# A change to a kernel

A Trainium2 kernel in raw Bass. Each change is traced through the code before it is run; then its result is given, and at the end why.

## The inputs

From the reference program:

~~~python
D_MODEL = 2048
BATCH = 1
SEQ = 1024
DEPTH = 1
DEC_BATCH = 8
DEC_SEQ = 16
PAST_LEN = 512
CHUNK = 64
QBLOCK = 128
D_ATTN = D_MODEL // 2
D_CONV = D_MODEL - D_ATTN
N_HEADS = 8
HEAD_DIM = D_ATTN // N_HEADS
N_KV_HEADS = 2
KV_GROUP = N_HEADS // N_KV_HEADS
KV_DIM = N_KV_HEADS * HEAD_DIM
N_IDX_HEADS = 16
IDX_DIM = 64
TOPK_MAX = 256
CONV_WIDTH = 3
RMS_EPS = 1e-6
SPLIT_SIZES = (D_ATTN, KV_DIM, KV_DIM, D_ATTN, N_IDX_HEADS * IDX_DIM, IDX_DIM, N_IDX_HEADS,
               D_CONV, D_CONV, D_CONV, D_CONV)
D_PROJ = 3 * D_ATTN + 2 * KV_DIM + N_IDX_HEADS * IDX_DIM + IDX_DIM + N_IDX_HEADS + D_CONV * 3
kernel_name = "hybrid_dsa_shortconv_stream_step"
_drawn_inputs = setup_inputs
def setup_inputs(seed: int = 0) -> dict:
    key = jax.random.key(seed)
    ks = jax.random.split(key, 12)
    f32 = jnp.float32
    return {
        "x_prompt": jax.random.normal(ks[0], (BATCH, SEQ, D_MODEL), f32),
        "x_sample": jax.random.normal(ks[1], (DEC_BATCH, DEC_SEQ, D_MODEL), f32),
        "cache_k": jax.random.normal(ks[2], (DEPTH, DEC_BATCH, PAST_LEN, N_KV_HEADS, HEAD_DIM), f32),
        "cache_v": jax.random.normal(ks[3], (DEPTH, DEC_BATCH, PAST_LEN, N_KV_HEADS, HEAD_DIM), f32),
        "cache_idx_k": jax.random.normal(ks[4], (DEPTH, DEC_BATCH, PAST_LEN, IDX_DIM), f32),
        "state_conv": jax.random.normal(ks[5], (DEPTH, DEC_BATCH, CONV_WIDTH - 1, D_CONV), f32),
        "g_pre": 1.0 + 0.05 * jax.random.normal(ks[6], (DEPTH, D_MODEL), f32),
        "w_in": jax.random.normal(ks[7], (DEPTH, D_MODEL, D_PROJ), f32) * D_MODEL ** -0.5,
        "w_conv": jax.random.normal(ks[8], (DEPTH, CONV_WIDTH, D_CONV), f32) * CONV_WIDTH ** -0.5,
        "w_out": jax.random.normal(ks[9], (DEPTH, D_MODEL, D_MODEL), f32) * D_MODEL ** -0.5,
        "g_post": 1.0 + 0.05 * jax.random.normal(ks[10], (DEPTH, D_MODEL), f32),
    }
def setup_inputs(seed=0):
    import zlib
    import numpy as np
    out = dict(_drawn_inputs(seed))
    spreads = {}
    factors = {}
    for name, (base, spread) in spreads.items():
        noise = np.random.default_rng([zlib.crc32(name.encode()), seed]).standard_normal(out[name].shape)
        drawn = base * np.exp(spread * noise) if base else spread * noise
        out[name] = __import__('jax').numpy.asarray(drawn.astype(out[name].dtype))
    for name, factor in factors.items():
        out[name] = (out[name] * factor).astype(out[name].dtype)
    return out
~~~

## The kernel

This version passes the check below. Parts that the changes do not touch are left out, as marked.

~~~python
from contextlib import ExitStack
import concourse.bass as bass
from concourse import mybir
F32 = mybir.dt.float32
F32R = mybir.dt.float32r
BF16 = mybir.dt.bfloat16
ALU = mybir.AluOpType
ACT = mybir.ActivationFunctionType
AX_X = mybir.AxisListType.X
P = 128
D = 2048
KT = D // P
SEQ, NB, NS = 1024, 8, 16
PAST = 512
T_A, T_B = 512 + NB * NS, 512
# ... lines 16 to 19 left out
HD, IH, ID = 128, 16, 64
TOPK = 256
KEYS_S = PAST + NS
HALF_S = KEYS_S // 2
TOPK_S = min(TOPK, KEYS_S // 4)
# ... lines 25 to 127 left out
def bank_table():
    uses = [(-4, 0.6, "kiwi", 0), (-4, 0.6, "kiwi", 1)]
    for p in range(NPAIR):
        t = PAIR_OPS * p
        ends = (6.5, 6.9, 6.6, 6.8, 7.2, 7.3, 7.9) if p == 1 else (2.6, 4.8, 3.6, 4.6, 5.6, 6.5, 7.4)
        uses += [(t + i, t + end, p, i) for i, end in enumerate(ends)]
# ... lines 134 to 136 left out
    free, last, bank, after = [-9.0] * 8, [None] * 8, {}, {}
    for start, end, *name in sorted(uses, key=lambda x: x[0]):
# ... lines 139 to 141 left out
        free[at], last[at] = end, tuple(name)
# ... lines 143 to 172 left out
def index_steps(b):
    out = [("QI", b, 0)]
    for hp in range(IH // 2):
        out += [("HEAD", b, hp)]
        if hp == 2:
# ... lines 178 to 184 stand in the diff
    for b in blocks:
        out += [("S", b, kv, h) for h in range(4)] + [("NRM", b, kv), ("PT", b, kv, 0)]
        if b != blocks[-1]:
            out += [("QQ", b + 1, kv)]
        out += [("PT", b, kv, j) for j in range(1, b + 1)] + [("ZZ", b, kv)]
    return out
def stream_softmax_steps():
    out = [("QQS",), ("KS", 0)]
    for b in range(NB):
        out += [("SS", b)] + ([("VT", b - 1)] if b else []) + ([("KS", b + 1)] if b + 1 < NB else []) + [("PS", b), ("VS", b)]
    return out + [("VT", NB - 1), ("ZS",)]
# ... lines 196 to 202 left out
SPILLED_BY = {"IK": ("kiwi", 0), "QI": ("qi", 7), "QS": ("qi", 7), "KK": ("k", 1), "VV": ("v", 1), "QQS": ("ga", 7),
              "FIN": ("o", KT - 1)}
def spilled_at(step):
    kind = step[0]
    source = ("ga", 3 + 4 * step[2]) if kind == "QQ" else SPILLED_BY.get(kind)
    if source is None:
# ... lines 209 to 217 left out
    kind = TILES[n - 1][1]
# ... lines 219 to 223 left out
def placement():
# ... lines 225 to 227 left out
    SLOT, HOP, LAND, SLACK = 1.37, 0.15, 4.5, 2.0
    def last(*kinds):
        return max([done[s][2] for s in done if s[0] in kinds], default=0.0)
    def end(step):
        return done[step][2] if step in done else 0.0
    def selected(b):
        rounds = round_steps(b)
        return end(rounds[-1]) if rounds[-1] in done else 1e9
    def landed(step):
        kind = step[0]
        if kind in ("IK", "KK"):
            return last("IK", "VV", "ZS") + LAND
        if kind == "VV":
            return end(("KK",) + step[1:]) + LAND
        if kind == "QI":
            return last("QI", "QQ", "SS") + LAND
        if kind == "QQ":
            mask = end(("CHUNKS", step[1])) if step[1] < 2 else selected(step[1])
# ... lines 246 to 251 left out
        if kind == "SS":
            return max(last("VS", "ZZ"), end(("KS", step[1])), end(("QQS",))) + LAND
        if kind == "IKS":
            return end(("IKS", step[1] - 2)) + LAND
        return LAND
    def ready(step):
        kind = step[0]
        if kind in SPILLED_BY or kind in ("QQ", "IKS", "SS", "KS"):
# ... lines 260 to 263 left out
        if kind == "HEAD":
            _, b, hp = step
            need = [last("IK"), end(("QI", b, hp // 4)), end(("HEAD", b, hp - 1)) - 0.5, last("ZZ", "VT", "SEL")]
            older = BLOCKS.index(b) - 2
            if hp == 0 and older >= 0:
                need.append(selected(BLOCKS[older]))
# ... lines 270 to 277 stand in the diff
            recent = sorted(done[s][1] for s in done if s[0] == "S")[-2:]
            return max(last("QQ"), last("KK"), last("ZZ", "VT", "HEAD", "ISCS"), recent[0] - 1.0 if len(recent) > 1 else 0)
        if kind == "PT":
            _, b, kv, j = step
            return max(end(("VV", group_of(b), kv)), end(("NRM", b, kv)) if j == 0 else end(("PT", b, kv, j - 1)) - 0.5)
        if kind == "ZZ":
            return last("PT")
        if kind == "PS":
            return max(end(("SS", step[1])), last("VT"))
# ... lines 287 to 293 left out
    def round_time(step):
        w = KEYS_S if step[1] == "s" else P * (step[1] + 1)
        return 0.45 + 0.00208 * w + (1.0 if step == round_steps(step[1])[-1] else 0)
    def run(step):
        nonlocal pe, act, dve
        kind = step[0]
        n = P * (step[1] + 1) if kind in ("HEAD", "S", "NRM", "QQ", "PT") else 0
        if kind == "HEAD":
            for _ in range(2):
                pe += 2 * (max(n, 256) / 2400 + 0.05)
                act = max(act, pe + HOP) + 0.16 + n * 0.00083
                dve = max(dve, act + HOP) + 0.25 + n * 0.00104
        elif kind == "S":
            pe += 3 * (max(n, 256) / 2400 + 0.05)
            dve = max(dve, pe + HOP) + 0.6 + n * 0.00105
# ... lines 309 to 313 left out
        elif kind == "PT":
            pe += 0.6
            act = max(act, pe + HOP) + 0.62
            if step[3]:
                pe = max(pe, end(("PT",) + step[1:3] + (step[3] - 1,))) + 0.75
            dve = max(dve, act + HOP) + 0.72
        elif kind == "ZZ":
            pe += 0.75
            dve = max(dve, pe + HOP) + 0.72
        elif kind == "HS":
            pe += 0.65
# ... lines 325 to 332 stand in the diff
            act = max(act, dve + HOP) + 0.95
            dve = max(dve, act + HOP) + 0.75
        elif kind == "PS":
            pe += 0.75
            act = max(act, pe + HOP) + 0.9
        elif kind == "VS":
            pe += 1.3
            act = max(act, pe + HOP) + 0.35
        elif kind == "VT":
            pe += 0.15
            dve = max(dve, pe + HOP) + 0.32
        elif kind == "TK":
            dve += round_time(step)
        elif kind in ("IK", "KK", "VV"):
            w = 512 if step[1] == "A" else 1024
            act = max(act, now) + 0.2 + w * 0.00085
            dve = max(dve, act + HOP) + (0.2 + w * 0.00105) * 1.5
        elif kind in ("QI", "QQ", "IKS", "QS"):
            a, d = {"QI": (1.1, 1.3), "QQ": (0.65, 0.9), "IKS": (0.65, 1.5), "QS": (1.9, 2.7)}[kind]
            act = max(act, now) + a
            dve = max(dve, act + HOP) + d
        elif kind in ("CHUNKS", "ISCS"):
            dve = max(dve, now) + 0.7
        done[step] = (pe, act, dve) if kind not in ("ZS", "KS", "QQS") else (pe, pe, pe)
    def rounds_until(time, slot):
        nonlocal picks
        while picks < len(SELECTED):
            step = SELECTED[picks]
            opened = ("ISCS",) if step[1] == "s" else ("HEAD", step[1], IH // 2 - 1)
# ... lines 362 to 385 left out
    for i, step in enumerate([("RMS", 0)] + [("FIN", i) for i in range(4)]):
        side.setdefault(late + 3 * (i > 0) + 16 * max(i - 1, 0), []).append(step)
    for i, step in enumerate([("RMS", 1)] + [("FIN", i) for i in range(4, 7)]):
# ... lines 389 to 401 left out
LOADING = ("IK", "QI", "QS", "IKS", "KK", "VV", "QQ", "QQS", "KS", "SS", "FIN")
def released_by(step):
    kind, n = step[0], NTH[step]
# ... lines 405 to 410 left out
    if kind in ("IK", "KK"):
# ... lines 412 to 424 left out
    if kind == "IKS":
# ... lines 426 to 451 left out
def build(nc, x_prompt, x_sample, x_a, x_b, cache_k, cache_v, cache_idx_k, state_conv, g_pre, w_in, w_conv, w_out, g_post,
# ... lines 453 to 467 left out
    with ExitStack() as ctx:
        def semaphores(names):
            return tuple(ctx.enter_context(nc.semaphore(name)) for name in names.split())
        def semaphore_ring(name, k):
            return [ctx.enter_context(nc.semaphore(f"{name}{i}")) for i in range(k)]
        (sem_w_hi, sem_w_lo, sem_gemm, sem_passed, sem_nat_pe, sem_nat_cp, sem_nat_sq, sem_o_cp, sem_o_pe,
         sem_cg_rdy, sem_hc_rdy,
         sem_gb_silu, sem_gb_used, sem_const, sem_wcv_ld, sem_st_ld, sem_g_ld) = semaphores(
            "w_hi w_lo gemm passed nat_pe nat_cp nat_sq o_cp o_pe "
            "cg_rdy hc_rdy gb_silu gb_used const wcv_ld st_ld g_ld")
        (sem_x_ssq, sem_x_ms, sem_x_rt, sem_x_dg, sem_rs_pe, sem_rs_cp, sem_x_sc, sem_x_sum, sem_x_hi, sem_x_lo,
         sem_x_s2, sem_xb_n, sem_xb_hi, sem_xb_lo, sem_gt_ld, sem_cs_out, sem_z_hi, sem_z_lo, sem_z5_ld, sem_z5_hi,
         sem_z5_lo) = semaphores(
            "x_ssq x_ms x_rt x_dg rs_pe rs_cp x_sc x_sum x_hi x_lo x_s2 xb_n xb_hi xb_lo gt_ld cs_out z_hi z_lo "
            "z5_ld z5_hi z5_lo")
        (sem_wsum, sem_cmb, sem_evc, sem_kw_cp, sem_kw_rdy, sem_kw_out, sem_ga_sc, sem_gb_sc) = semaphores(
            "wsum cmb evc kw_cp kw_rdy kw_out ga_sc gb_sc")
        (sem_ik_ld, sem_ik_hi, sem_ik_lo, sem_qi_ld, sem_qi_hi, sem_qi_lo, sem_head_pe, sem_relu, sem_isum, sem_mask,
# ... lines 486 to 492 stand in the diff
            "z_dve")
        (sem_z_out, sem_qqs_ld, sem_ss_pe, sem_ss_max, sem_ss_nb, sem_ss_exp, sem_ss_norm,
         sem_ps_tr, sem_ps_cp, sem_pvs_pe, sem_vs_cp, sem_vt_pe, sem_vs_dve, sem_zs_out) = semaphores(
            "z_out qqs_ld ss_pe ss_max ss_nb ss_exp ss_norm ps_tr ps_cp pvs_pe vs_cp vt_pe vs_dve zs_out")
        (sem_o_ms, sem_o_rt, sem_fin, sem_fin_out, sem_dve_chain, sem_pool_chain) = semaphores(
# ... lines 498 to 513 left out
        def sb(name, shape, dt=F32, stack=ctx):
            return stack.enter_context(nc.sbuf_tensor(name, shape, dt))
# ... lines 516 to 523 left out
        c_us = conv[:, 2440:2440 + NB * 18].rearrange("p (b t) -> p b t", b=NB)
# ... lines 525 to 527 left out
            by_x = (r < 8) + len([x for x in range(KT) if x % XB == r])
            by_a = len([x for x in range(KT) if x % ZA == r]) if g else 0
            place = conv[:, 512 * r:512 * (r + 1)] if r < 6 else z_more[r - 6]
            return place, sem_a_ld[r], 16 * (by_x + by_a + k // (4 if g else ZA) + 1)
        x_nat = [conv[:, 1024 * i:1024 * (i + 1)] for i in range(3)]
        nat = sb("nat", [P, 5, P])
        o_junk = [nat[:, 2 * u:2 * u + 2].rearrange("p i d -> p (i d)").bitcast(BF16) for u in range(2)]
        kw = nat[:].rearrange("p i d -> p (i d)")
        gbc = sb("gbc", [P, D])
        x_sum = [gbc[:, 640 * i:640 * (i + 1)].rearrange("p (k t) -> p k t", k=CHUNK) for i in range(3)]
        diag, ones = gbc[:, 0:640], gbc[:, 640:768]
        xb_slot = ([conv[:, 512 * i:512 * (i + 1)] for i in range(6)] + [gbc[:, 512 * i:512 * (i + 1)] for i in range(3)]
                   + [nat[:].rearrange("p i d -> p (i d)")[:, 0:512]])
        rs_b = gbc[:, 1536:2048]
        rs_a = sb("rs_a", [P, T_A])
        z_more = [w_sum[:, 0:4].rearrange("p k e -> p (k e)"), w_sum[:, 4:8].rearrange("p k e -> p (k e)"), rs_a[:, 0:512],
                  kw[:, 0:512]]
        g_t = sb("g_t", [P, KT])
# ... lines 546 to 552 stand in the diff
        cs_s = sb("cs_s", [P, 8, 2 * NB])
        u_prev = sb("u_prev", [P, 8, 2])
        top8 = sb("top8", [P, 8])
        zs_rows = sb("zs_rows", [P, P])
        o_ssq = sb("o_ssq", [P, 5, PAIRS])
# ... lines 558 to 574 left out
        F = sb("F", [P, 4096], F32, attention)
# ... lines 576 to 587 left out
        pt_hi = sb("pt_hi", [P, 2, 512], F32R, attention)
        pt_lo = sb("pt_lo", [P, 2, 512], F32R, attention)
        sga = sb("sga", [P, 2, 512], F32, attention)
        zat = sb("zat", [P, 512], F32, attention)
        qs_raw = F[:, 0:2048].rearrange("p (b h q) -> p b h q", b=NB, h=IH)
        qs_v = qv[:].rearrange("p (b h q) -> p b h q", b=NB, h=IH)
        ik_raw = F[:, 2048:2048 + 2 * KEYS_S].rearrange("p (u x) -> p u x", u=2)
        r_s = F[:, 3104:3104 + KEYS_S]
        ik_hi = [keys_hi[:, 0:KEYS_S], q_hi[:].rearrange("p u t -> p (u t)")[:, 0:KEYS_S]]
        ik_lo = [keys_lo[:, 0:KEYS_S], q_lo[:].rearrange("p u t -> p (u t)")[:, 0:KEYS_S]]
        kts = F[:, 0:4 * KEYS_S].rearrange("p (u k x) -> p u k x", u=2, k=2)
        p_s, vs_new = F[:, 2816:2816 + KEYS_S], F[0:NS, 3840:4096]
        vs = sga[:].rearrange("p u (t e) -> p (u t) e", t=2)
# ... lines 601 to 606 stand in the diff
        act_s_hi = sb("act_s_hi", [P, KT, P], F32R)
        act_s_lo = sb("act_s_lo", [P, KT, P], F32R)
        o_nat = sb("o_nat", [P, 5, D])
        fin_o = sb("fin_o", [P, 2, D // 2])
        fin_x = sb("fin_x", [P, 2, D // 2])
        x_more = sb("x_more", [P, D // 2])
        z5_raw = fin_o[:].rearrange("p u d -> p (u d)").rearrange("p (k t) -> p k t", k=KT)
        ps = ctx.enter_context(nc.psum_tensor("ps", [P, 8, 512], F32))
# ... lines 615 to 648 left out
        def _(sp):
# ... lines 650 to 730 left out
            def index_loads(step):
# ... lines 732 to 756 left out
                elif kind == "QS":
                    spilled("A", "qi", 7)
                    sp.wait_ge(sem_gemm, OPS_A)
                    for r in range(2):
                        for b in range(NB):
                            c = 512 + NS * b
                            sp.dma_start(qs_raw[ID * r:ID * r + ID, b], z_qi[:, c:c + NS].rearrange("(h d) q -> d h q", d=ID)
                                         ).then_inc(sem_qs_ld, 16)
                    for j in range(2):
                        for h in range(8):
                            row = ID + 8 * j + h
                            src = z_kiwi[row:row + 1, 512:T_A].rearrange("o (b q) -> (o q) b", q=NS)
                            sp.dma_start(wicol[NS * h:NS * h + NS, j], src, allow_slow_non_contiguous=True
                                         ).then_inc(sem_wi_ld, 16)
                elif kind == "IKS":
# ... lines 772 to 775 left out
                    for r in range(2):
                        part = ik_raw[ID * r:ID * r + ID, b % 2]
                        sp.dma_start(part[:, 0:PAST], cache_idx_k[b]).then_inc(sem_iks_ld[b % 2], 16)
                        sp.dma_start(part[:, PAST:KEYS_S], z_kiwi[0:ID, 512 + NS * b:512 + NS * (b + 1)]
                                     ).then_inc(sem_iks_ld[b % 2], 16)
            def softmax_loads(step):
# ... lines 782 to 816 left out
                elif kind == "QQS":
# ... lines 818 to 821 left out
                    for b in range(NB):
                        c = 512 + NS * b
                        sp.dma_start(qraw[:, P * b:P * b + P].rearrange("p (h q) -> p h q", h=8),
                                     z_q[:, c:c + NS].rearrange("(h d) q -> d h q", d=P)).then_inc(sem_qqs_ld, 16)
                    sp.dma_start(z_s, z_ga[:, 512:T_A].rearrange("(h d) t -> d h t", d=P)).then_inc(sem_qqs_ld, 16)
                elif kind == "KS":
# ... lines 828 to 831 left out
                    c = 512 + NS * b
                    sp.dma_start(kts[:, b % 2, :, PAST:KEYS_S], z_k[:, c:c + NS].rearrange("(k d) t -> d k t", d=P)
# ... lines 834 to 837 left out
                    for h in range(8):
                        sp.dma_start(msk[NS * h:NS * h + NS, b % 2, 0:KEYS_S],
                                     z_mask[8 * P + NS * b:8 * P + NS * (b + 1), 0:KEYS_S]
# ... lines 841 to 850 left out
            def stores(step):
                kind, n = step[0], NTH[step]
                if kind == "CHUNKS" or (kind == "TK" and last_rounds(step)):
                    b = step[1]
                    m = MASKS.index(b)
                    w, r = (KEYS_S, 8 * P) if b == "s" else (P * (b + 1), P * b)
# ... lines 857 to 864 left out
                elif kind == "ZS":
                    sp.wait_ge(sem_vs_dve, NB)
# ... lines 867 to 920 left out
            def pair_loads(p, i):
# ... lines 922 to 932 left out
                if p == 1 and i == 4:
                    sp.wait_ge(sem_kw_rdy, 1)
                    sp.dma_start(z_kiwi[:, 0:T_A], kw).then_inc(sem_kw_out, 16)
# ... lines 936 to 1003 left out
        def _(pool):
            chain = [0]
            def link(ins):
                chain[0] += 1
                ins.then_inc(sem_pool_chain, 1)
                pool.wait_ge(sem_pool_chain, chain[0])
            def split_low(h):
                pool.wait_ge(sem_w_hi, h + 1)
                r = h % RING
                nc.gpsimd.tensor_tensor(w_lo[:, r], weight_source(h), w_hi[:, r].bitcast(F32), ALU.subtract
                                        ).then_inc(sem_w_lo, 1)
            link(nc.gpsimd.memset(ident[:], 0.0))
            link(nc.gpsimd.affine_select(out=ident[:], in_=ident[:], compare_op=ALU.not_equal, fill=1.0, base=0,
                                         pattern=[[-1, P]], channel_multiplier=1))
            pool.sem_inc(sem_const, 1)
            link(nc.gpsimd.memset(sel[:], 0.0))
            own = sel[:, 112:112 + NS]
            for h in range(8):
                link(nc.gpsimd.affine_select(out=own, in_=own, compare_op=ALU.not_equal, fill=1.0, base=-NS * h,
                                             pattern=[[-1, NS]], channel_multiplier=1))
            pool.sem_inc(sem_const, 1)
            pool.wait_ge(sem_w_lo, OPS_A)
            for o in range(OPS_A, OPS - LOWS_LATE):
                split_low(o)
        @block.tensor
        def _(pe):
            def transpose(out, in_):
                return nc.tensor.transpose(out, in_, ident[0:in_.shape[0], 0:in_.shape[0]])
            def bank_free(name):
                before = BANK_AFTER[name]
                if before is None:
# ... lines 1035 to 1046 left out
            def product(o, bank, u, start, stop, ready=None):
                pe.wait_ge(sem_w_lo, o + 1)
                for k in range(KT // 2):
                    if ready is not None and k % CHUNK == 0:
                        pe.wait_ge(sem_x_lo, 4 * READY[ready] + k // CHUNK + 1)
                    for wt, parts in ((w_hi, (0, 1)), (w_lo, (0,))):
                        for part in parts:
                            last = nc.tensor.matmul(ps[:, bank, 0:HALF_A], wt[:, o % RING, k], xop[:, u, part, k],
                                                    start=(start and k == 0 and wt is w_hi and part == 0),
                                                    stop=(stop and k == KT // 2 - 1 and wt is w_lo))
# ... lines 1057 to 1075 left out
            def turn_kiwi():
                bank_free(("turn", 0))
                pe.wait_ge(sem_const, 1)
                pe.wait_ge(sem_kw_rdy, 1)
                rows = slice(ID, ID + IH)
                for i in range(5):
                    last = nc.tensor.transpose(ps[:, BANK["turn", 0], IH * i:IH * (i + 1)], kw[rows, P * i:P * (i + 1)],
# ... lines 1083 to 1093 left out
            def gemm(n, s):
# ... lines 1095 to 1102 left out
                for k in range(PER * s, PER * (s + 1)):
# ... lines 1104 to 1106 left out
                    for wt, parts in ((w_hi, (act_hi, act_lo)), (w_lo, (act_hi,))):
                        for a in parts:
                            last = nc.tensor.matmul(ps[:, bank, 0:T_B], wt[:, r, k % 8], a[:, k],
                                                    start=(k == 0 and wt is w_hi and a is act_hi),
                                                    stop=(k == KT - 1 and wt is w_lo))
# ... lines 1112 to 1115 left out
            def out_gemm(n, s):
# ... lines 1117 to 1121 left out
                for i in SHARES[len(tiles)][s % 4]:
# ... lines 1123 to 1134 left out
                    for k in range(2):
# ... lines 1136 to 1139 left out
                        for part, (a, wt) in enumerate(((hi, w_hi), (hi, w_lo), (lo, w_hi))):
                            last = nc.tensor.matmul(out_place(pair, i), a, out_weights(wt, h)[:, k],
                                                    start=(kk == 0 and part == 0), stop=(kk == KT - 1 and part == 2))
# ... lines 1143 to 1161 left out
            def index_step(step):
# ... lines 1163 to 1178 left out
                elif kind == "HS":
# ... lines 1180 to 1183 left out
                    pe.wait_ge(sem_hs_r, n)
                    lhs = qs_v[:, b, 8 * j:8 * j + 8].rearrange("p h q -> p (h q)")
                    for x in range(2):
                        cut = slice(HALF_S * x, HALF_S * (x + 1))
                        for i, rhs in enumerate((ik_hi[b % 2], ik_lo[b % 2])):
                            last = nc.tensor.matmul(ps[:, 4 + x, 0:HALF_S], lhs, rhs[:, cut], start=(i == 0), stop=(i == 1))
                    last.then_inc(sem_hs_pe, 1)
# ... lines 1191 to 1200 stand in the diff
                for i, (lhs, rhs) in enumerate(((v_hi, pt_hi), (v_lo, pt_hi), (v_hi, pt_lo))):
                    if i == 2:
                        pe.wait_ge(sem_pt_lo, p + 1)
                    last = nc.tensor.matmul(ps[:, 4, :], lhs[:, P * j:P * j + P], rhs[:, p % 2],
                                            start=(j == 0 and i == 0), stop=(j == count - 1 and i == 2))
                last.then_inc(sem_pv_pe, 1)
            def softmax_step(step):
                kind, n = step[0], NTH[step]
                if kind == "S":
# ... lines 1210 to 1216 left out
                    if h == 0:
                        pe.wait_ge(sem_isum, 2 * before(step, "HEAD"))
                        pe.wait_ge(sem_iscs, 1)
# ... lines 1220 to 1238 left out
                elif kind == "SS":
                    b = step[1]
                    pe.wait_ge(sem_ksk_ld[b % 2], 32 * (b // 2 + 1))
                    pe.wait_ge(sem_qqs_ld, 16 * (NB + 1))
# ... lines 1243 to 1247 left out
                    for kv in range(2):
                        for x in range(2):
                            last = nc.tensor.matmul(ps[64 * kv:64 * kv + 64, 6 + x, 0:HALF_S],
                                                    qraw[:, P * b + 64 * kv:P * b + 64 * kv + 64],
                                                    kts[:, b % 2, kv, HALF_S * x:HALF_S * (x + 1)], start=True, stop=True)
                    last.then_inc(sem_ss_pe, 1)
                elif kind == "PS":
# ... lines 1255 to 1261 left out
                    transpose(ps[0:NS, 5, 0:P], p_s[:, PAST:KEYS_S]).then_inc(sem_ps_tr, 1)
                elif kind == "VS":
# ... lines 1264 to 1266 left out
                    for t in range(5):
                        r = P if t < 4 else NS
# ... lines 1269 to 1301 left out
        def _(act):
            def copy(out, in_):
                return nc.scalar.activation(out, in_, ACT.Copy)
            def split_high(o):
# ... lines 1306 to 1316 left out
                copy(w_hi[:, o % RING], weight_source(o)).then_inc(sem_w_hi, 1)
# ... lines 1318 to 1325 left out
            def operand_high(name, c):
# ... lines 1327 to 1338 left out
                copy(xop[:, u, 0, k], src).then_inc(sem_x_hi, 1)
# ... lines 1340 to 1344 left out
                cut = slice(0, 5) if group == "A" else slice(5, 9)
                act.wait_ge(sem_x_ms, 1 + (group == "B"))
                nc.scalar.activation(x_rt[:, cut], x_ms[:, cut], ACT.Sqrt).then_inc(sem_x_rt, 1)
            def xb_high(k):
                act.wait_ge(sem_xb_n, k + 1)
                act.wait_ge(sem_gemm, OPS_A - PAIR_OPS + k // 5 + 1)
                copy(act_hi[:, k], xb_slot[k % XB]).then_inc(sem_xb_hi, 1)
            def kiwi_out():
                act.wait_ge(sem_gemm, FIRST_OPS)
                copy(kw[:, 0:HALF_A], ps[:, BANK["kiwi", 0], 0:HALF_A])
                copy(kw[:, HALF_A:T_A], ps[:, BANK["kiwi", 1], 0:HALF_A]).then_inc(sem_kw_cp, 1)
            def pair_out(p, j):
                base, first = FIRST_OPS + PAIR_OPS * p, pair_tiles(p)[0]
                left, right = slice(0, HALF_A), slice(HALF_A, T_A)
                act.wait_ge(sem_gemm, base + (1, 1, 3, 3)[j])
                if j < 2:
# ... lines 1361 to 1371 left out
                copy(out, ps[:, BANK[p, i], 0:HALF_A]).then_inc(sem_evc, 1)
# ... lines 1373 to 1392 left out
            def z_high(g, k):
# ... lines 1394 to 1397 left out
                copy(act_hi[:, k], place).then_inc(sem_z_hi, 1)
            def z5_high():
                act.wait_ge(sem_z5_ld, 16)
                copy(act_s_hi[:], z5_raw).then_inc(sem_z5_hi, 1)
            def evacuate(n):
# ... lines 1403 to 1416 left out
                elif kind == "cg":
                    act.wait_ge(sem_hc_rdy, c)
                    act.wait_ge(sem_xb_lo, KT)
                    copy(like(c_cg), src).then_inc(sem_cg_rdy, 1)
# ... lines 1421 to 1440 left out
            def index_step(step):
                kind, n = step[0], NTH[step]
                if kind == "IK":
# ... lines 1444 to 1446 left out
                    act.wait_ge(sem_hs_pe, before(step, "HS"))
                    act.wait_ge(sem_head_pe, 2 * before(step, "HEAD"))
                    copy(keys_hi[:, 0:w], raw[:, 0:w]).then_inc(sem_ik_hi, 1)
                elif kind == "QI":
                    act.wait_ge(sem_qi_ld, 32 * (n + 1))
                    act.wait_ge(sem_head_pe, 2 * before(step, "HEAD"))
                    act.wait_ge(sem_hs_pe, before(step, "HS"))
                    act.wait_ge(sem_pv_pe, before(step, "PT"))
                    copy(qv[:, 1024 * step[2]:1024 * step[2] + 1024], qraw[:]).then_inc(sem_qi_hi, 1)
# ... lines 1456 to 1460 left out
                elif kind == "QS":
                    act.wait_ge(sem_qs_ld, 16 * 2 * NB)
                    act.wait_ge(sem_head_pe, 2 * before(step, "HEAD"))
                    copy(qv[:], F[:, 0:2048]).then_inc(sem_qs_hi, 1)
                elif kind == "IKS":
                    b = step[1]
                    act.wait_ge(sem_iks_ld[b % 2], 64 * (b // 2 + 1))
                    act.wait_ge(sem_head_pe, 2 * before(step, "HEAD"))
                    act.wait_ge(sem_hs_pe, 2 * max(b - 1, 0))
                    copy(ik_hi[b % 2], ik_raw[:, b % 2]).then_inc(sem_iks_hi, 1)
# ... lines 1471 to 1476 stand in the diff
                    w = 512 if step[1] == "A" else 1024
                    act.wait_ge(sem_kk_ld, (16, 32, 64, 96)[n])
                    act.wait_ge(sem_s_pe, before(step, "S"))
                    act.wait_ge(sem_head_pe, 2 * before(step, "HEAD"))
                    act.wait_ge(sem_hs_pe, 2 * NB)
                    copy(keys_hi[:, 0:w], raw[:, 0:w]).then_inc(sem_kk_hi, 1)
                elif kind == "VV":
# ... lines 1484 to 1487 left out
                    act.wait_ge(sem_hs_pe, 2 * NB)
                    copy(v_hi[:, 0:w], raw[:, 0:w]).then_inc(sem_vv_hi, 1)
                elif kind == "QQ":
# ... lines 1491 to 1493 left out
                    act.wait_ge(sem_hs_pe, 2 * NB)
                    copy(q_hi[:, u], qraw[:, 512 * u:512 * u + 512]).then_inc(sem_qq_hi, 1)
# ... lines 1496 to 1501 left out
                elif kind == "PT":
                    act.wait_ge(sem_pt_pe, n + 1)
                    act.wait_ge(sem_pv_pe, max(n - 1, 0))
                    copy(pt_hi[:, n % 2], ps[:, 6 + n % 2]).then_inc(sem_pt_hi, 1)
# ... lines 1506 to 1509 left out
                elif kind == "PS":
# ... lines 1511 to 1514 left out
                    copy(pts[:, 0:4], ps[:, 4].rearrange("p (t n) -> p t n", t=4))
                    copy(pts[0:NS, 4], ps[0:NS, 5, 0:P]).then_inc(sem_ps_cp, 1)
                elif kind == "VS":
                    act.wait_ge(sem_pvs_pe, n + 1)
                    act.wait_ge(sem_vt_pe, n)
                    copy(zs_rows[:], ps[:, 5, 0:P]).then_inc(sem_vs_cp, 1)
# ... lines 1521 to 1526 left out
            act.wait_ge(sem_const, 1)
# ... lines 1528 to 1611 left out
        def _(dve):
            chain = [0]
            def link(ins):
                chain[0] += 1
                ins.then_inc(sem_dve_chain, 1)
                dve.wait_ge(sem_dve_chain, chain[0])
            def low(out, x, hi):
                return nc.vector.tensor_tensor(out, x, hi.bitcast(F32), ALU.subtract)
            def inverse_root(s):
                link(nc.vector.reciprocal(s[3], s[2]))
                link(nc.vector.tensor_tensor(s[2], s[3], s[3], ALU.mult))
                link(nc.vector.tensor_tensor(s[2], s[2], s[1], ALU.mult))
                link(nc.vector.tensor_scalar(s[2], s[2], -0.5, 1.5, ALU.mult, ALU.add))
# ... lines 1625 to 1647 left out
            def weight_low(o):
# ... lines 1649 to 1654 left out
                low(w_lo[:, r], weight_source(o), w_hi[:, r]).then_inc(sem_w_lo, 1)
# ... lines 1656 to 1658 left out
            def operand_low(name, c):
# ... lines 1660 to 1666 left out
                low(xop[:, u, 1, k], src, xop[:, u, 0, k]).then_inc(sem_x_lo, 1)
# ... lines 1668 to 1688 left out
            def roots(group):
# ... lines 1690 to 1692 left out
                link(nc.vector.tensor_tensor(x_rt[:, cut], x_sums[:, cut, 0], x_sums[:, cut, 1], ALU.add))
                nc.vector.tensor_scalar(x_ms[:, cut], x_rt[:, cut], 1.0 / D, EPS, ALU.mult, ALU.add
                                        ).then_inc(sem_x_ms, 1)
            def root_diagonals(group):
# ... lines 1697 to 1699 left out
                link(inverse_root((None, x_ms[:, cut], x_rt[:, cut], x_rs[:, cut])))
# ... lines 1701 to 1706 left out
            def roots_out(group):
                n = int(group == "B")
                dve.wait_ge(sem_rs_pe, n + 1)
                if group == "A":
# ... lines 1711 to 1714 left out
                    nc.vector.tensor_tensor(kw, kw, rs_a[:], ALU.mult).then_inc(sem_kw_rdy, 1)
# ... lines 1716 to 1721 left out
            def xb_low(k):
                dve.wait_ge(sem_xb_hi, k + 1)
                low(act_lo[:, k], xb_slot[k % XB], act_hi[:, k]).then_inc(sem_xb_lo, 1)
# ... lines 1725 to 1736 left out
            def finish(p):
# ... lines 1738 to 1743 left out
                elif kind == "cg":
                    nc.vector.tensor_tensor(e0, e0, rs_a[:], ALU.mult)
                    link(nc.vector.tensor_tensor(e1, e1, rs_a[:], ALU.mult))
# ... lines 1747 to 1749 left out
                    nc.vector.tensor_copy(c_us[:, :, 0:2], st[:, c].rearrange("p (b j) -> p b j", b=NB))
                    nc.vector.tensor_tensor(c_up[:, 2:514], e0[:, 0:512], e1[:, 0:512], ALU.mult)
                    link(nc.vector.tensor_tensor(c_us[:, :, 2:18], e0[:, 512:T_A].rearrange("p (b t) -> p b t", b=NB),
                                                 e1[:, 512:T_A].rearrange("p (b t) -> p b t", b=NB), ALU.mult))
                    nc.vector.tensor_copy(cs_s[:, c].rearrange("p (b j) -> p b j", b=NB), c_us[:, :, 16:18])
                    nc.vector.tensor_copy(u_prev[:, c], c_up[:, 512:514]).then_inc(sem_hc_rdy, 1)
                else:
                    nc.vector.tensor_tensor(e1, e1, rs_a[:], ALU.mult).then_inc(sem_gb_sc, 1)
                    link(nc.vector.tensor_tensor(e0, e0, rs_a[:], ALU.mult))
                    link(nc.vector.tensor_tensor(c_y[:, 0:T_A], c_y[:, 0:T_A], e0, ALU.mult))
# ... lines 1760 to 1766 left out
            def taps(group, c):
                if group == "A" and c == 0:
                    dve.wait_ge(sem_wcv_ld, 16)
                yp, ys_ = c_y[:, 0:512], c_y[:, 512:640].rearrange("p (b t) -> p b t", b=NB)
                parts = [(yp, lambda j: c_up[:, j:j + 512])]
                if group == "A":
                    parts.append((ys_, lambda j: c_us[:, :, j:j + NS]))
                for j in range(3):
                    w = wcv[:, j, c:c + 1]
                    for x, (y, u) in enumerate(parts):
                        if j == 0:
                            ins = nc.vector.tensor_scalar(y, u(0), w, None, ALU.mult)
                        else:
                            ins = nc.vector.scalar_tensor_tensor(out=y, in0=u(j), scalar=w, in1=y, op0=ALU.mult,
                                                                 op1=ALU.add)
                        if x == len(parts) - 1:
                            link(ins)
            def z_low(g, k):
                m = k + KT * g
                dve.wait_ge(sem_z_hi, m + 1)
                low(act_lo[:, k], z_place(g, k)[0], act_hi[:, k]).then_inc(sem_z_lo, 1)
            def z5_low():
                dve.wait_ge(sem_z5_hi, 1)
                low(act_s_lo[:], z5_raw, act_s_hi[:]).then_inc(sem_z5_lo, 1)
            def conv_input(n):
# ... lines 1792 to 1795 left out
                link(nc.vector.tensor_tensor(c_up[:, 2:514], ps[:, a, 0:512], c_cg[:, 0:512], ALU.mult))
# ... lines 1797 to 1799 left out
            def conv_taps(n):
# ... lines 1801 to 1803 left out
                link(nc.vector.tensor_tensor(like(c_y), src, like(c_y), ALU.mult))
# ... lines 1805 to 1816 left out
            def turned_out(n):
# ... lines 1818 to 1825 left out
                if kind == "kiwi":
                    link(nc.vector.tensor_copy(wi_nat[:, 5:9], first[:, :, ID:ID + IH]))
                else:
# ... lines 1829 to 1833 left out
                    link(nc.vector.tensor_copy(nat[:, 0:4], first))
# ... lines 1835 to 1856 left out
            def index_step(step):
                kind, n = step[0], NTH[step]
                if kind == "IK":
                    w = 512 if step[1] == "A" else 1024
                    dve.wait_ge(sem_ik_hi, n + 1)
                    low(keys_lo[:, 0:w], raw[:, 0:w], keys_hi[:, 0:w]).then_inc(sem_ik_lo, 1)
                elif kind == "QI":
                    dve.wait_ge(sem_qi_hi, n + 1)
                    cut = (slice(64, 128), slice(1024 * step[2], 1024 * step[2] + 1024))
                    low(qv[cut], qraw[64:128, :], qv[cut]).then_inc(sem_qi_lo, 1)
                elif kind == "HEAD":
                    _, b, hp = step
                    t, isc = b + (b >= 4), scores(b)
                    for odd in range(2):
# ... lines 1871 to 1876 left out
                        else:
                            dve.wait_ge(sem_isum, 2 * n + odd)
                            ins = nc.vector.scalar_tensor_tensor(out=like(isc), in0=v, scalar=wi, in1=like(isc),
                                                                 op0=ALU.mult, op1=ALU.add)
                        ins.then_inc(sem_isum, 1)
                elif kind == "TK":
                    _, b, r = step
                    isc = scores(b)
                    w = KEYS_S + PAD_S if b == "s" else P * (b + 1)
                    if r == 0 and b == "s":
                        dve.wait_ge(sem_iscs, 1)
                    if r == 0 and b != "s":
                        dve.wait_ge(sem_isum, 2 * before(step, "HEAD"))
                        link(nc.vector.memset(isc[0:64, w - 64:w], NEG_LATER))
                    link(nc.vector.max(top8[:], isc[:, 0:w]))
                    link(nc.vector.match_replace(isc[:, 0:w], top8[:], isc[:, 0:w], NEG_TAKEN))
                    if last_rounds(step):
                        dve.wait_ge(sem_mask_out, 16 * MASKS.index(b))
                        w = KEYS_S if b == "s" else w
                        link(nc.vector.tensor_scalar(msk_new[:, 0:w], isc[:, 0:w], NEG_CUT, NEG_MASK,
                                                     ALU.is_gt, ALU.mult))
                        dve.sem_inc(sem_mask, 1)
                elif kind == "CHUNKS":
# ... lines 1900 to 1902 left out
                    link(nc.vector.memset(msk_new[:, 0:w], 0.0))
                    link(nc.vector.memset(msk_new[0:64, w - 64:w], NEG_MASK))
                    dve.sem_inc(sem_mask, 1)
                elif kind == "QS":
                    dve.wait_ge(sem_qs_hi, 1)
                    low(qv[64:128, :], F[64:128, 0:2048], qv[64:128, :]).then_inc(sem_qs_lo, 1)
                elif kind == "IKS":
                    b = step[1]
                    dve.wait_ge(sem_iks_hi, b + 1)
                    low(ik_lo[b % 2], ik_raw[:, b % 2], ik_hi[b % 2]).then_inc(sem_iks_lo, 1)
                elif kind == "HS":
                    _, b, j = step
# ... lines 1915 to 1921 stand in the diff
                        dve.wait_ge(sem_hs_relu, b + 1)
# ... lines 1923 to 1928 stand in the diff
                    nc.vector.memset(isc[:, KEYS_S:KEYS_S + PAD_S], 3.0e38)
                    nc.vector.tensor_copy(isc[:, 0:KEYS_S].rearrange("p (a n) -> p a n", a=2), ps[:, 6:8, 0:HALF_S]
                                          ).then_inc(sem_iscs, 1)
            def divide(b, h, n):
                dve.wait_ge(sem_s_exp, n + 1)
                link(nc.vector.reciprocal(rs[:, h:h + 1], sm[:, h:h + 1]))
                p = p_all[:, h, 0:P * (b + 1)]
                nc.vector.tensor_scalar(p, p, rs[:, h:h + 1], None, ALU.mult).then_inc(sem_s_norm, 1)
            def softmax_step(step):
                kind, n = step[0], NTH[step]
                if kind == "KK":
                    w = 512 if step[1] == "A" else 1024
                    dve.wait_ge(sem_kk_hi, n + 1)
                    low(keys_lo[:, 0:w], raw[:, 0:w], keys_hi[:, 0:w]).then_inc(sem_kk_lo, 1)
                elif kind == "VV":
                    w = 512 if step[1] == "A" else 1024
                    dve.wait_ge(sem_vv_hi, n + 1)
                    low(v_lo[:, 0:w], raw[:, 0:w], v_hi[:, 0:w]).then_inc(sem_vv_lo, 1)
                elif kind == "QQ":
                    u = n % 2
                    dve.wait_ge(sem_qq_hi, n + 1)
                    low(q_lo[:, u], qraw[:, 512 * u:512 * u + 512], q_hi[:, u]).then_inc(sem_qq_lo, 1)
# ... lines 1951 to 1968 left out
                elif kind == "PT":
                    dve.wait_ge(sem_pt_hi, n + 1)
                    low(pt_lo[:, n % 2], ps[:, 6 + n % 2], pt_hi[:, n % 2]).then_inc(sem_pt_lo, 1)
# ... lines 1972 to 1975 left out
                elif kind == "SS":
# ... lines 1977 to 1981 left out
                    m = msk[:, b % 2, 0:KEYS_S].rearrange("p (a n) -> p a n", a=2)
                    nc.vector.tensor_tensor_reduce(out=p_s.rearrange("p (a n) -> p a n", a=2), in0=ps[:, 6:8, 0:HALF_S],
# ... lines 1984 to 1988 left out
                    link(nc.vector.reciprocal(rs_s, sm_s))
                    nc.vector.tensor_scalar(p_s, p_s, rs_s, None, ALU.mult).then_inc(sem_ss_norm, 1)
                elif kind == "VT":
                    b = step[1]
                    dve.wait_ge(sem_vt_pe, b + 1)
                    g = z_s[:, :, NS * b:NS * b + NS]
                    nc.vector.tensor_tensor(g, ps[:, 4, 0:P].rearrange("p (h q) -> p h q", h=8), g, ALU.mult
                                            ).then_inc(sem_vs_dve, 1)
            def final_step(step):
                kind, n = step[0], NTH[step]
                if kind == "RMS":
# ... lines 2000 to 2003 left out
                    link(nc.vector.tensor_reduce(some[0], o_ssq[:, cut, :], AX_X, ALU.add))
                    nc.vector.tensor_scalar(some[1], some[0], 1.0 / D, EPS, ALU.mult, ALU.add).then_inc(sem_o_ms, 1)
                    dve.wait_ge(sem_o_rt, n + 1)
                    link(inverse_root(some))
# ... lines 2008 to 2164 left out
def kernel(**inputs):
# ... lines 2166 to 2170 left out
    streams = np.asarray(inputs["x_sample"]).reshape(NB * NS, D)
# ... lines 2172 to 2210 left out
~~~

## The check

Each version is built for the chip and then run in the instruction-level simulator with its race detector on. The run must end, and the outputs must be finite and agree with the reference within bounds. A version can fail by a data race, a semaphore race, a deadlock, NaN or inf, wrong values, a read of memory that it has not written, or a refusal by the build. The simulator fills memory that was never written with NaN and refuses most reads of bytes that still belong to an earlier tile.

## Change 1, to the kernel above

~~~diff
--- before.py
+++ after.py
@@ -178,7 +178,10 @@
             out += [("QI", b, 1)]
     return out
 def stream_index_steps():
-    return [("QS",)] + [step for b in range(NB) for step in (("IKS", b), ("HS", b, 0), ("HS", b, 1), ("SEL", b))] + [("ISCS",)]
+    out = [("QS",), ("IKS", 0)]
+    for b in range(NB):
+        out += [("HS", b, 0), ("HS", b, 1), ("RL", b)] + ([("IKS", b + 1)] if b + 1 < NB else []) + [("SEL", b)]
+    return out + [("ISCS",)]
 def softmax_steps(group, kv):
     blocks = range(4) if group == "A" else range(4, 8)
     out = [("KK", group, kv), ("QQ", blocks[0], kv), ("VV", group, kv)]
@@ -270,8 +273,10 @@
             return max(need)
         if kind == "HS":
             return max(end(("IKS", step[1])), last("HS"))
+        if kind == "RL":
+            return 0.0
         if kind == "SEL":
-            return end(("HS", step[1], 1))
+            return end(("RL", step[1]))
         if kind == "ISCS":
             return selected(2)
         if kind == "S":
@@ -325,8 +330,11 @@
             if step[2]:
                 act = max(act, pe + HOP) + 0.62
             dve = max(dve, pe + HOP, act + HOP if step[2] else 0) + 0.8
+        elif kind == "RL":
+            act = max(act, dve + HOP) + 0.64
+            dve = max(dve, act + HOP) + 0.6
         elif kind == "SEL":
-            pe += 1.1
+            pe += 0.55
         elif kind == "SS":
             pe += 1.1
             dve = max(dve, pe + HOP) + 1.1
@@ -486,7 +494,7 @@
          sem_mask_out) = semaphores(
             "ik_ld ik_hi ik_lo qi_ld qi_hi qi_lo head_pe relu isum mask mask_out")
         (sem_qs_ld, sem_wi_ld, sem_qs_hi, sem_qs_lo, sem_iks_hi, sem_iks_lo, sem_hs_pe, sem_hs_relu, sem_hs_r, sem_sel_pe,
-         sem_iscs) = semaphores("qs_ld wi_ld qs_hi qs_lo iks_hi iks_lo hs_pe hs_relu hs_r sel_pe iscs")
+         sem_rs_hi, sem_rs_lo, sem_iscs) = semaphores("qs_ld wi_ld qs_hi qs_lo iks_hi iks_lo hs_pe hs_relu hs_r sel_pe sum_hi sum_lo iscs")
         (sem_kk_ld, sem_kk_hi, sem_kk_lo, sem_vv_ld, sem_vv_hi, sem_vv_lo, sem_qq_hi, sem_qq_lo, sem_s_pe, sem_s_max,
          sem_s_nb, sem_s_exp, sem_s_norm, sem_pt_pe, sem_pt_hi, sem_pt_lo, sem_pv_pe, sem_z_dve) = semaphores(
             "kk_ld kk_hi kk_lo vv_ld vv_hi vv_lo qq_hi qq_lo s_pe s_max s_nb s_exp s_norm pt_pe pt_hi pt_lo pv_pe "
@@ -546,7 +554,7 @@
         wi_nat = sb("wi_nat", [P, 9, IH])
         wicol = sb("wicol", [P, 2, NB])
         ident = sb("ident", [P, P])
-        sel = sb("sel", [P, 112 + P])
+        sel = sb("sel", [P, 112 + P], F32R)
         wcv = sb("wcv", [P, 3, 8])
         st = sb("st", [P, 8, 2 * NB])
         cs_p = sb("cs_p", [P, 8, 2])
@@ -601,6 +609,7 @@
         pts = nat
         z_s = raw[:].rearrange("p (h t) -> p h t", h=8)
         p_all = F[:, :].rearrange("p (h s) -> p h s", h=4)
+        r_hi, r_lo = (x[:].rearrange("p u t -> p (u t)")[:, 0:KEYS_S] for x in (pt_hi, pt_lo))
         attention.close()
         def scores(b):
             return isc2[:, BLOCKS.index(b) % 2]
@@ -1191,10 +1200,12 @@
                 elif kind == "SEL":
                     b = step[1]
                     pe.wait_ge(sem_const, 2)
-                    pe.wait_ge(sem_hs_r, 2 * (b + 1))
+                    pe.wait_ge(sem_rs_lo, b + 1)
                     for x in range(2):
-                        last = nc.tensor.matmul(ps[:, 6 + x, 0:HALF_S], sel[:, 112 - NS * b:112 - NS * b + P],
-                                                r_s[:, HALF_S * x:HALF_S * (x + 1)], start=(b == 0), stop=(b == NB - 1))
+                        for part in (r_hi, r_lo):
+                            last = nc.tensor.matmul(ps[:, 6 + x, 0:HALF_S], sel[:, 112 - NS * b:112 - NS * b + P],
+                                                    part[:, HALF_S * x:HALF_S * (x + 1)], start=(b == 0 and part is r_hi),
+                                                    stop=(b == NB - 1 and part is r_lo))
                     last.then_inc(sem_sel_pe, 1)
             def value_product(p, j, count):
                 pe.wait_ge(sem_pt_hi, p + 1)
@@ -1471,6 +1482,10 @@
                 elif kind == "HS" and step[2] == 1:
                     act.wait_ge(sem_hs_pe, n + 1)
                     nc.scalar.activation(ps[:, 4:6, 0:HALF_S], ps[:, 4:6, 0:HALF_S], ACT.Relu).then_inc(sem_hs_relu, 1)
+                elif kind == "RL":
+                    act.wait_ge(sem_hs_r, 2 * (step[1] + 1))
+                    act.wait_ge(sem_sel_pe, step[1])
+                    copy(r_hi, r_s).then_inc(sem_rs_hi, 1)
             def softmax_step(step):
                 kind, n = step[0], NTH[step]
                 if kind == "KK":
@@ -1915,7 +1930,6 @@
                     out, v, wi = r_s.rearrange("p (a n) -> p a n", a=2), ps[:, 4:6, 0:HALF_S], wicol[:, j, b:b + 1]
                     if j == 0:
                         dve.wait_ge(sem_hs_pe, n + 1)
-                        dve.wait_ge(sem_sel_pe, b)
                         dve.wait_ge(sem_wi_ld, 16 * 16)
                         nc.vector.tensor_scalar(out, v, 0.0, wi, ALU.max, ALU.mult).then_inc(sem_hs_r, 1)
                     else:
@@ -1923,6 +1937,9 @@
                         dve.wait_ge(sem_hs_r, n)
                         nc.vector.scalar_tensor_tensor(out=out, in0=v, scalar=wi, in1=out, op0=ALU.mult, op1=ALU.add
                                                        ).then_inc(sem_hs_r, 1)
+                elif kind == "RL":
+                    dve.wait_ge(sem_rs_hi, step[1] + 1)
+                    low(r_lo, r_s, r_hi).then_inc(sem_rs_lo, 1)
                 elif kind == "ISCS":
                     dve.wait_ge(sem_sel_pe, NB)
                     isc = scores("s")
~~~

### Trace

1. The hunks, in order.
- `stream_index_steps`: adds step `("RL", b)`, and moves `IKS(b+1)` ahead of `SEL(b)`.
- `ready`: RL is always ready; SEL follows RL.
- `run`: model times for RL and SEL.
- Semaphores: `sem_rs_hi`, `sem_rs_lo`, named `sum_hi`, `sum_lo`.
- `sel`: becomes F32R, [128, 240].
- `r_hi, r_lo`: views of `pt_hi`, `pt_lo`, 528 columns.
- PE SEL: waits `sem_rs_lo`; four matmuls into banks 6 and 7.
- ACT RL: copies `r_s` to `r_hi`.
- DVE HS j=0: loses its `sem_sel_pe` wait.
- DVE RL: `low(r_lo, r_s, r_hi)`.

2. Step order. For b=0 the list gives QS, IKS0, HS(0,0), HS(0,1), RL0, IKS1, SEL0. For b=3 it gives HS(3,0), HS(3,1), RL3, IKS4, SEL3. For b=7 there is no IKS8, so RL7, SEL7, ISCS. Each IKS(b) still precedes HS(b,0). The loops that hand steps to the engine functions are left out, so the handling of a new kind there cannot be confirmed. The printed functions dispatch by `kind`, and each engine concerned gains an RL branch.

3. Names. The left side holds qs_ld, wi_ld, qs_hi, qs_lo, iks_hi, iks_lo, hs_pe, hs_relu, hs_r, sel_pe, rs_hi, rs_lo, iscs, which is 13. The string holds 13 in the same positions, with sum_hi and sum_lo in places 11 and 12. `sum_hi` and `sum_lo` repeat no printed name. The total of semaphores cannot be formed, but the growth is two.

4. Views. `pt_hi` is [128, 2, 512]; flattened it is 1024 columns, and KEYS_S = 512+16 = 528 fit. `HALF_S` is 264, so each matmul writes 264 fp32, 1056 bytes, inside one 2 KiB bank. `part[:, 264:528]` is in bounds.

5. Can `start` go wrong because of object identity? `for part in (r_hi, r_lo)` yields the very objects compared with `part is r_hi`. At b=0, bank 6 gets start=True with hi, then lo accumulates; bank 7 likewise. At b=3 none starts. At b=7 only lo stops. The Trainium skill says `first_mm` clears only the bank holding the output, so bank 7's start leaves bank 6 alone. The count is right.

6. Who writes `sel` as F32R? `nc.gpsimd.memset(sel[:], 0.0)` and eight `affine_select` calls on `own`, a slice of the same tensor, each linked through `sem_pool_chain`. Then `sem_const` reaches 2, and PE waits `sem_const, 2`. Values 0 and 1 are exact in a reduced format. Slices run from 112:240 at b=0 to 0:128 at b=7, in bounds of 240. Both matmul operands are now F32R. Whether Pool's select takes that dtype is not settled by a printed line or the Trainium skill; this stays a small build risk. Other uses of `sel`, if any, lie in left-out lines.

7. Is `r_s` complete when ACT reads it? ACT waits `sem_hs_r, 2 * (step[1] + 1)`: 2 at b=0, 8 at b=3, 16 at b=7. HS(b,0) and HS(b,1) each increment once, so both are complete. DVE's `low` also reads `r_s`, written by its own engine. DVE waits `sem_rs_hi, b+1`, which ACT's copy raises only after the `hs_r` wait. That closes the same-engine read-after-write through semaphores.

8. The removed wait: can HS(b+1,0) overwrite `r_s` too early? Its old reader was PE; the new readers are ACT's copy and DVE's `low`. The copy of round b is complete because DVE's RL(b) waited `sem_rs_hi, b+1` earlier in its own queue. For `low`, HS(b+1,0) waits `sem_hs_pe, n+1`: 3 for HS(1,0). PE issues that product after SEL0, which waited `sem_rs_lo, 1`, raised by `low`. So the later write is ordered behind the read by a semaphore path as well. PE no longer reads `r_s`, and the removed wait loses its purpose.

9. Reuse of `r_hi` and `r_lo`. ACT's RL(b) waits `sem_sel_pe, b`: 0, then 1, up to 7. That means SEL(b-1) has finished reading both parts. SEL(b-1) had waited for `sem_rs_lo` = b, so DVE's read of the old `r_hi` is also finished. DVE's write of `r_lo` follows `sem_rs_hi` = b+1, which follows the same `sel_pe` wait. Both single buffers are protected. PE reads after `sem_rs_lo` = b+1, which implies `rs_hi` = b+1.

10. Can PT own `pt_hi` at the same time? The first PT on ACT waits `sem_pv_pe, 0`, so it brings no protection of its own. It also waits `sem_pt_pe, 1`. PE's S step with h=0 waits `sem_iscs, 1`; ISCS on DVE waits `sem_sel_pe, NB` = 8. PT needs the scores of S and follows them on PE's queue. Hence every PT write follows SEL7, and no earlier PT can be reading when RL writes. PT's `pt_lo` follows its own `pt_hi`. This closes.

11. The first write into `pt_hi` now comes earlier: do older tiles still use those bytes? RL0 follows HS0, which follows `sem_qs_ld`, whose DMAs follow `sp.wait_ge(sem_gemm, OPS_A)`. That gates it behind the group A products. What lies beneath is set in left-out lines, and F, from the same stack, is already written after the same wait. Later tenants, `fin_o` and `fin_x`, belong to the end, after the PT uses. No overlap is shown.

12. Does the order deadlock? ACT: IKS0, relu 0, RL0, IKS1, relu 1. DVE: IKS0, HS(0,0), HS(0,1), RL0, IKS1, HS(1,0). PE: HS(0,0), HS(0,1), SEL0, HS(1,0). RL0 on ACT needs HS(0,1) on DVE, which needs relu 0, earlier on ACT. SEL0 needs DVE RL0, which needs ACT RL0. ACT IKS1 waits `sem_hs_pe, 2*max(1-1,0)` = 0; IKS2 waits 2, i.e. HS0, already issued. ACT RL1 waits `sem_sel_pe, 1`, SEL0, which precedes HS(1,0) on PE. No cycle. The DMA gate of IKS at lines 772 to 775 is left out and unaltered.

13. Banks. HS uses 4 and 5, SEL 6 and 7; RL touches no PSUM. PE's next HS still has `pe.wait_ge(sem_hs_r, n)` against DVE's reads of 4 and 5. ISCS reads 6 and 7 after eight SELs. HEAD against HS and SEL rests on left-out waits and on order.

14. Values. `low` subtracts the stored `r_hi` from the full `r_s`, so hi plus lo keeps nearly all of fp32, and the selector is exact. This is the same form as the other split products; a changed top-k choice is unlikely.

15. Weighing: no fault follows from the printed lines. The riskiest new access is RL's writing of `pt_hi`, closed against PT by `pe.wait_ge(sem_iscs, 1)`; the dropped wait on `r_s` is closed by `sem_rs_hi` and the PE path through `sem_rs_lo`. What remains is the build's acceptance of F32R on Pool and the left-out dispatch. The forecast is a pass.

Verdict before the run: it passes the check (chance of passing: 80 in 100).

### Result

The version was refused by the build.

~~~text
AssertionError: memset: ap has dtype dt.float32r, which MEMSET cannot write (the compiler back end fails NEFF generation with NCC_IXCG864, an ISA check); memset a float32 bitcast of the access pattern instead, ap.bitcast(dt.float32), which fills it with the constant's float32 bits (a float32r matmul truncates the low 12 mantissa bits of whatever the tile holds)
  line 2217, in kernel: build(nc, *args)
  line 1012, in build: @block.gpsimd
  line 1028, in _: link(nc.gpsimd.memset(sel[:], 0.0))
~~~

## Trying a fix

The build refuses `link(nc.gpsimd.memset(sel[:], 0.0))`, line 1028 of the message, because its access pattern has dtype float32r, which MEMSET cannot write. The change's line `sel = sb("sel", [P, 112 + P], F32R)` set it off: Pool's fill takes its dtype from the tile. Step 6 named this memset but doubted only the select. The eight `affine_select` calls on `own` inherit the same dtype; the build stopped before them, so their acceptance is not shown. This repair is meant to give Pool float32 views and PE a float32r selector. Bitcasting both Pool views does so and leaves the declaration and the four SEL matmuls as the change set them. The `ident` memset has a float32 tile, and no other printed memset targets an F32R tile.

~~~diff
--- before.py
+++ after.py
@@ -1026,6 +1026,6 @@
                                          pattern=[[-1, P]], channel_multiplier=1))
             pool.sem_inc(sem_const, 1)
-            link(nc.gpsimd.memset(sel[:], 0.0))
-            own = sel[:, 112:112 + NS]
+            link(nc.gpsimd.memset(sel[:].bitcast(F32), 0.0))
+            own = sel[:, 112:112 + NS].bitcast(F32)
             for h in range(8):
                 link(nc.gpsimd.affine_select(out=own, in_=own, compare_op=ALU.not_equal, fill=1.0, base=-NS * h,
~~~

Both Pool writers now see float32, as before the change. The element size is unchanged, so the bitcast keeps offsets, shape and the 240 columns; 0.0 and 1.0 survive the truncation of 12 mantissa bits. No semaphore or space is added. Hidden faults remain possible: the left-out dispatch of `RL`, or the earlier use of the bytes under `pt_hi` and `pt_lo`. The printed waits order everything else, so a pass is likely. Chance of passing: 80 in 100.

The patched version was refused by the build.

~~~text
DOES NOT COMPILE: [INTERNAL_ERROR] [NCC_INLA001] Unhandled exception with message: === BIR verification failed ===
Reason: Instruction output is consumed by FP32r matmult I-8427 but is not rounded to FP32r
Instruction: I-1897
Opcode: TensorScalarAffineSelect
Instruction Source: (TensorScalarAffineSelect: I-1897)Source Kernel "kernel:"File "kernel.py",line 1031
Output index: 0
Argument AP:
Access Pattern: [[240,128],[1,16]]
Offset: 112
Memory Location: {sel}@SB<0,82240>(128x960)#Internal DebugInfo: <sel||[128, 240]>
[cut]
~~~

### A second try, on top of the first

The first patch fell short: the MEMSET refusal is gone, but its claim that float32 views on Pool suffice was wrong. The build now wants an `affine_select` output that feeds an FP32r matmul to be rounded to FP32r. It names the `TensorScalarAffineSelect` I-1897 at line 1031, whose output is `{sel}` at offset 112, 16 columns of 240: `own`, written as float32 and read by SEL's matmul I-8427. The rest of the message is cut. A repair needs `sel` written only by instructions with F32R output. `zs_rows` is float32, 128 columns, and its only printed write is VS, much later. The 16 selector columns and 112 zeros fit it exactly; two Pool `tensor_tensor` products, which square the 0s and 1s, then fill `sel`'s 112 + 128 columns.

~~~diff
--- before.py
+++ after.py
@@ -1026,9 +1026,11 @@
                                          pattern=[[-1, P]], channel_multiplier=1))
             pool.sem_inc(sem_const, 1)
-            link(nc.gpsimd.memset(sel[:].bitcast(F32), 0.0))
-            own = sel[:, 112:112 + NS].bitcast(F32)
+            link(nc.gpsimd.memset(zs_rows[:], 0.0))
+            own = zs_rows[:, 0:NS]
             for h in range(8):
                 link(nc.gpsimd.affine_select(out=own, in_=own, compare_op=ALU.not_equal, fill=1.0, base=-NS * h,
                                              pattern=[[-1, NS]], channel_multiplier=1))
+            link(nc.gpsimd.tensor_tensor(sel[:, 0:112], zs_rows[:, NS:P], zs_rows[:, NS:P], ALU.mult))
+            link(nc.gpsimd.tensor_tensor(sel[:, 112:112 + P], zs_rows[:], zs_rows[:], ALU.mult))
             pool.sem_inc(sem_const, 1)
             pool.wait_ge(sem_w_lo, OPS_A)
~~~

Every printed writer of `sel` now has F32R output, in the `tensor_tensor` form that Pool already uses for `w_lo`. Both products are linked before `sem_const` reaches 2, and SEL waits for that; ACT's later write of `zs_rows` follows PE's VS, behind SEL on PE's queue. No space or semaphore is added. Left over are a possible left-out use of `zs_rows`, the dispatch of `RL`, and the bytes under `pt_hi`. A pass is likely. Chance of passing: 80 in 100.

The patched version passed the check.

The run confirms that `sel` may be filled by the two Pool `tensor_tensor` products and that the reuse of `zs_rows` raises no race in the check; it was not run on a chip. The patch cures the fault and gives up nothing of the change. The printed lines do not show that `zs_rows` is otherwise free, that `w_lo` is F32R, or that VS stands behind SEL on PE's queue; the second try took these from left-out lines. Its statement that a repair needs `sel` written only by instructions with F32R output goes beyond the messages: the first advises a float32 bitcast for a memset, and the printed part of the second names only a select. The first try's "The printed waits order everything else" is too strong: HEAD against HS rests on left-out waits.

## Why change 1 failed

One rule of the build refuses the change, and a second refuses the first repair. A memset may not write a float32r access pattern, whatever the constant. And, as the second message puts it for a select, output that an FP32r matmul consumes must be rounded to FP32r; a float32 view of the tile satisfies the first rule and, for the selects, breaks the second. Both come from the messages. Before the change `sel` had the default `F32`, so the fills were legal and SEL's matmul was not an FP32r one.

On a chip. The build refuses this version, so no program exists and nothing reaches a chip.

The trace in hindsight. Step 6 went wrong. It quoted `nc.gpsimd.memset(sel[:], 0.0)` and saw that `sel` had become F32R, then took the exactness of 0 and 1 as the main matter. It asked about legality only for Pool's select, never for the memset, called that "a small build risk", and carried it into step 15 beside a forecast of a pass. That forecast was wrong, and the access to doubt most was the fill of `sel`, not RL's write of `pt_hi` that step 15 named.

Exactness does not settle the second rule either: the selects write only 0 and 1, yet the build refused their float32 output.

The printed code gave a hint. The printed writes to the F32R tiles `pt_hi`, `pt_lo`, `act_s_hi` and `act_s_lo` are `copy` activations or `tensor_tensor` subtractions, with the tile itself as output. That pattern called for a closer check, though it does not state the rules.

The semaphore recounts in steps 8, 9 and 12 agree with the printed code. The refused builds did not test them, and the patched version, which passed, keeps those lines.

To carry over. When a change retypes a tile to float32r for a matmul, list every instruction that writes the tile and check that each may write the dtype it is given, and that the build takes its output as rounded to FP32r. A memset may not write float32r, whatever the constant; the message advises a float32 bitcast for it, and the runs do not show whether a memset so written would pass here. A float32 view of the tile does not round a select's output.
